# A change to a kernel

A Trainium2 kernel in Tile. Each change is traced through the code before it is run; then its result is given, and at the end why.

## The inputs

From the reference program:

~~~python
D_MODEL = 1024
BATCH = 1
SEQ = 2048
DEPTH = 1
HEAD_DIM = 64
HEADS_PER_GROUP = 8
DILATION_GROUPS = ((128, 1), (512, 4), (2048, 16))
N_GROUPS = len(DILATION_GROUPS)
ATTN_QKV_WIDTH = N_GROUPS * HEADS_PER_GROUP * HEAD_DIM
ATTN_OUT_WIDTH = HEADS_PER_GROUP * HEAD_DIM
BAND_BLOCK = 128
ROPE_THETA = 10000.0
LRU_WIDTH = 1024
LRU_BLOCKS = 16
LRU_BLOCK_WIDTH = LRU_WIDTH // LRU_BLOCKS
CONV_WIDTH = 4
LRU_C = 8.0
N_BRANCHES = 2
SPLIT_SIZES = (ATTN_QKV_WIDTH, ATTN_QKV_WIDTH, ATTN_QKV_WIDTH, ATTN_OUT_WIDTH,
               LRU_WIDTH, LRU_WIDTH, N_BRANCHES * D_MODEL)
IN_WIDTH = sum(SPLIT_SIZES)
SPLIT_POINTS = [int(v) for v in np.cumsum(SPLIT_SIZES)[:-1]]
DEEPNORM_ALPHA = (2.0 * DEPTH) ** 0.25
DEEPNORM_BETA = (8.0 * DEPTH) ** -0.25
LN_EPS = 1e-5
NEG_INF = -1e30
kernel_name = "hybrid_dilated_attn_rglru_deepnorm"
~~~

The reference program's inputs, by name, type and shape:

~~~text
x: float32 [1, 2048, 1024]
w_in: float32 [1, 1024, 9216]
b_in: float32 [1, 9216]
conv_w: float32 [1, 4, 1024]
conv_b: float32 [1, 1024]
lru_wr: float32 [1, 16, 64, 64]
lru_br: float32 [1, 1024]
lru_wi: float32 [1, 16, 64, 64]
lru_bi: float32 [1, 1024]
lru_lambda: float32 [1, 1024]
w_attn_proj: float32 [1, 512, 1024]
w_lru_proj: float32 [1, 1024, 1024]
w_out: float32 [1, 1024, 1024]
b_out: float32 [1, 1024]
ln_gain: float32 [1, 1024]
ln_bias: float32 [1, 1024]
~~~

## The kernel

This version passes the check below. Parts that the changes do not touch are left out, as marked.

~~~python
from contextlib import ExitStack
import concourse.bass as bass
import concourse.tile as tile
from concourse import mybir
from concourse.masks import make_identity
from concourse._compat import with_exitstack
F32 = mybir.dt.float32
F32R = mybir.dt.float32r
AF = mybir.ActivationFunctionType
ALU = mybir.AluOpType
PSUM = bass.MemoryType.PSUM
DRAM = bass.MemoryType.DRAM
P = 128
S = 2048
D = 1024
KT = 8
NCH = 4
CH = 512
HP = 4
NEG = 1e30
ALPHA = 2.0 ** 0.25
EPS = 1e-5
FT_Q, FT_K, FT_V = 0, 12, 24
FT_GA, FT_U, FT_GL, FT_MA, FT_MB = 36, 40, 48, 56, 64
@with_exitstack
def hybrid_block_kernel(ctx: ExitStack, tc: tile.TileContext, a: dict, out: bass.AP):
    nc = tc.nc
    sp, act, dve, pool, pe = nc.sync, nc.scalar, nc.vector, nc.gpsimd, nc.tensor
    def flat(t):
        return t.bitcast(F32)
    dram = ctx.enter_context(tc.tile_pool(name="dram", bufs=1, space=DRAM))
    ga_scr = dram.tile([4 * P, S], F32, name="ga_scr")
    o_scr = [[dram.tile([P, S], F32, name=f"o_scr{g}{hp}") for hp in range(HP)] for g in range(3)]
    st_scr = dram.tile([S, 48], F32, name="st_scr")
    at_scr = dram.tile([4 * P, S], F32, name="at_scr")
    hb_scr = dram.tile([D, S], F32, name="hb_scr")
    mg_scr = dram.tile([2 * D, S], F32, name="mg_scr")
    yb_scr = dram.tile([D, S], F32, name="yb_scr")
    v_scr = [[dram.tile([S, 256], F32, name=f"v_scr{g}{j}") for j in range(2)] for g in range(3)]
    qk_scr = {(n, u): dram.tile([P, S], F32, name=f"{n}_scr{u}") for u in range(12) for n in ("qh", "ql", "k")}
    wl_scr = [dram.tile([P, 7, CH], F32, name=f"wl_scr{p}") for p in range(36)]
    wf_scr = [dram.tile([P, 12, P], F32, name=f"wf_scr{f}") for f in range(8)]
    wo_scr = [dram.tile([P, D], F32, name=f"wo_scr{k}") for k in range(8)]
    u_scr = [dram.tile([P, CH], F32, name=f"u_scr{i}") for i in range(8)]
    cst = ctx.enter_context(tc.tile_pool(name="cst", bufs=1))
    ident = cst.tile([P, P], F32, name="ident")
    make_identity(nc, ident)
    mask = cst.tile([P, 256], F32, name="mask")
    pool.memset(mask, 0.0)
# ... lines 50 to 53 left out
    b72 = cst.tile([P, 72], F32, name="b72")
    act.dma_start(b72, a["b_in"])
    bh = cst.tile([P, 72], F32, name="bh")
    bn = cst.tile([P, 72], F32, name="bn")
    lr = cst.tile([P, 8, 8], F32, name="lr")
    act.dma_start(lr, a["lru_vec"])
    brh = cst.tile([P, 2, 8], F32, name="brh")
    sp2 = cst.tile([P, 8], F32, name="sp2")
    X = ctx.enter_context(tc.tile_pool(name="X", bufs=1))
    def big(slot, shape, dt, name):
        return (Y if slot[0] == "Y" else Z if slot[0] == "Z" else X).tile(shape, dt, name=name, tag=slot)
    now = {"n": 0}
    late, pe_late = [], []
    def later(lag, fn):
        late.append((now["n"] + lag, fn))
    def pe_later(lag, fn):
        pe_late.append((now["n"] + lag, fn))
    def run(queue):
        due = [x for x in queue if x[0] <= now["n"]]
        queue[:] = [x for x in queue if x[0] > now["n"]]
        for _, fn in due:
            fn()
    E = mybir.EngineType
    ctx.enter_context(tc.manual_schedule(engines={E.PE, E.Activation, E.DVE, E.Pool, E.SP}))
    UNIT = {1: "A11", 2: "A12", 3: "S4", 4: "A22", 5: "S1", 6: "S2", 7: "S3"}
    BLK = {1: "B11", 2: "B21", 3: "B22", 4: "T4", 5: "T1", 6: "T2", 7: "T3"}
    XSLOT = {"B11": "X2", "B21": "X3", "T2": "X4", "T3": "X5", "T1": "X1", "T4": "X0", "B12": "X0", "B22": "XA"}
    PLAIN = [(fi, k, c) for c in range(2) for fi in range(2) for k in range(2)]
    MID, EDGE, FIRST = (1, 6, 7, 5, 2, 4, 3), (1, 2, 6, 7, 4, 5, 3), (1, 2, 3, 6, 7, 5, 4)
    stA = ctx.enter_context(ExitStack())
    sl_p = stA.enter_context(tc.tile_pool(name="sl_p", bufs=1))
    ps = stA.enter_context(tc.tile_pool(name="ps", bufs=2, space=PSUM))
    NS, NL = 32, 4
    TRACE = False
    vacant = list(range(NS))
    home = {}
    def take(name, dt=F32R):
        if not vacant:
            raise RuntimeError(f"no slot at {now['n']}: {[x[1].name if hasattr(x[1],'name') else x[1] for x in home.values()]} chains {len(chains)}")
        i = vacant.pop(0)
        t = sl_p.tile([P, CH], dt, tag=f"s{i}", name=name)
        home[id(t)] = (i, t)
        return t
    def give(*ts):
        for t in ts:
            vacant.append(home.pop(id(t))[0])
    def give_sent(*ts):
        for t in ts:
            later(2, lambda t=t: give(t))
    lo_vacant = list(range(NL))
    def take_lo(name):
        i = lo_vacant.pop(0)
        return i, sl_p.tile([P, 2, CH], F32R, tag=f"lo{i}", name=name)
    half_t = cst.tile([P, 1], F32, name="half_t")
    dve.memset(half_t, 0.5)
    one_t = cst.tile([P, 1], F32, name="one_t")
    dve.memset(one_t, 1.0)
    LEN = 2.75
    chains = []
    left = {}
    class Ask:
        def __init__(self, lag=1, need=0, keep=3, cond=None, **eng):
            self.lag, self.need, self.cond, self.eng = lag, need and need + keep, cond, eng
    def spend(**eng):
        for k, v in eng.items():
            left[k] = left.get(k, 0.0) - v
    def start_chain(gen, rank=0):
        chains.append([now["n"], next(gen), gen, now["n"] + rank])
        chains.sort(key=lambda ch: ch[3])
    def run_chains():
        for ch in list(chains):
            while True:
                t, ask, gen, rank = ch
                if now["n"] < t + ask.lag or len(vacant) < ask.need:
                    break
                if ask.cond and not ask.cond():
                    break
                if any(left[e] <= 0 for e in ask.eng):
                    break
                spend(**ask.eng)
                try:
                    ch[:] = [now["n"], next(gen), gen, rank]
# ... lines 136 to 138 left out
    XB = {}
    xr = {}
    def new_block(n):
        XB[n] = big(XSLOT[n], [P, 4, 2, CH], F32R, f"x{n}") if XSLOT[n] != "XA" else \
            sl_p.tile([P, 4, 2, CH], F32R, tag="XA", name=f"x{n}")
    def hi_lo(n, kk, src, eng=dve):
        t = XB[n][:, kk]
        act.activation(t[:, 0], src, AF.Copy)
        eng.tensor_tensor(out=t[:, 1], in0=src, in1=flat(t[:, 0]), op=ALU.subtract)
    def load_raw(b, c, kk, use=""):
        kx = kk + (4 if b[1] == "2" else 0)
        r = xr[use + b, kk] = take(f"x{use}{b}{c}{kk}", F32)
        sp.dma_start(r, a["xT"][:, kx, c * CH:(c + 1) * CH])
    def drop_raw(b, kk):
        give(xr.pop((b, kk)))
    def tt(eng, out, in0, in1, op):
        eng.tensor_tensor(out=out, in0=in0, in1=in1, op=op)
    U, LO, raw = {}, {}, {}
    def load_w(s, n):
        r = raw[s, n] = take(f"w{n}_{s}", F32)
        sp.dma_start(r.rearrange("p (k f) -> p k f", f=P), w_part(s, "A21" if n[0] == "S" else n))
    def w_part(s, n):
        f = plan[s][1][int(n[1]) - 1][0]
        k = 4 * (int(n[2]) - 1)
        return a["w_in"][f, :, k:k + 4, :]
    def added(s, n, x):
        t = raw[s, n].rearrange("p (k f) -> p k f", f=P)
        pool.dma_start(t, w_part(s, x), accum_op=ALU.add)
    def sums(s):
        def add(n, x, y):
            t = raw[s, n] = take(f"{n}_{s}", F32)
            tt(pool if plan[s][0] and n == "S4" else dve, t, raw[s, x], raw[s, y], ALU.add)
        if plan[s][0]:
            add("S1", "A21", "A22")
# ... lines 173 to 179 left out
    def sum3(s):
        t = raw[s, "S3"] = raw.pop((s, "A21"))
        tt(dve, t, t, raw[s, "A11"], ALU.add)
        spend(DVE=.9)
    def prep_w(s, j):
        n = units_of(s)[j]
        r = raw.pop((s, n))
        h = take(f"h{n}_{s}")
        act.activation(h, r, AF.Copy)
# ... lines 189 to 192 left out
        if plan[s][2] is None or not plan[s][0]:
            eng = pool if j % 2 == 0 and s not in (0, 1, len(seq)) else dve
            tt(eng, l, r, flat(h), ALU.subtract)
            if eng is pool:
                spend(POOL=1.55)
            else:
                spend(DVE=.93)
        give(r)
        U[s, n] = (h, l)
        if plan[s][2] and not plan[s][0] and (j % 2 or j == 6):
            jj = j - j % 2
            t = LO[s, j // 2][1][:, 0:j - jj + 1]
            later(2, lambda: sp.dma_start(wl_scr[plan[s][3]][:, jj:j + 1], flat(t)))
    def load_lo(s, j):
        t = LO[s, j // 2] = take_lo(f"l{j}_{s}")
        n = 1 if j == 6 else 2
        sp.dma_start(flat(t[1][:, 0:n]), wl_scr[plan[s][3]][:, j:j + n])
    def units_of(s):
        return ("A11", "A12", "A21", "A22") if plan[s][2] is None else [UNIT[p] for p in plan[s][2]]
    CS = {}
    def blocks(t, g):
        return t.rearrange("p (r j) -> p j r", r=4 if g == 1 else 16)
    def qk_chain(rw, f, c):
# ... lines 216 to 247 left out
        for t, part in ((hi, "qh"), (rp, "ql")):
            dst = qk_scr[part, u]
            if g == 2:
                sp.dma_start(dst.rearrange("p (r i) -> p r i", r=16)[:, :, 32 * c:32 * c + 32],
                             flat(t).rearrange("p (r i) -> p r i", r=16))
            else:
                sp.dma_start(dst[:, c * CH:(c + 1) * CH], flat(t))
        give_sent(hi, rp)
    vs_free = [sl_p.tile([P, 4, P], F32, name=f"vs{j}") for j in range(2)]
    tog = {"n": 0}
    def v_chain(vt, sgn, f, c):
        g, hp = divmod(f - FT_V, 4)
        st = {}
        def turn():
            tp = st["tp"] = ps.tile([P, 4, P], F32, tag="t", name=f"vtp{f}_{c}", bufs=2)
            for b in range(4):
                pe.transpose(tp[:, b, :], flat(vt)[:, b * P:(b + 1) * P], ident)
            give(vt)
        yield Ask(cond=lambda: tog["n"] < 2)
        tog["n"] += 1
        pe_later(2, turn)
        yield Ask(lag=3, cond=lambda: len(vs_free) > 0, ACT=.66)
        vs = vs_free.pop(0)
        act.activation(vs, st["tp"], AF.Copy, scale=sgn)
        tog["n"] -= 1
        yield Ask()
        dst = v_scr[g][hp // 2][c * CH:(c + 1) * CH, (hp % 2) * P:(hp % 2) * P + P]
        sp.dma_start(dst.rearrange("(b p) f -> p b f", p=P), vs)
        vs_free.append(vs)
    def store_chain(t, dst):
        yield Ask()
        sp.dma_start(dst, t)
        give_sent(t)
    def mg_chain(y, sgn, f, c, bank=None):
        i = f - FT_MA
        if bank is None:
            yield Ask(lag=0, ACT=.66)
        act.activation(y, y if bank is None else bank, AF.Tanh, scale=0.5 * sgn, bias=bh[:, f:f + 1])
        if now["n"] >= base[NQ - 1]:
            act.dma_start(mg_scr[i * P:(i + 1) * P, c * CH:(c + 1) * CH], y)
            give(y)
            return
        if base[len(seq) - 2] + 3 <= now["n"] < base[len(seq) + 2]:
            act.dma_start(mg_scr[i * P:(i + 1) * P, c * CH:(c + 1) * CH], y)
            yield Ask()
            give_sent(y)
            return
        yield Ask()
        sp.dma_start(mg_scr[i * P:(i + 1) * P, c * CH:(c + 1) * CH], y)
        give_sent(y)
    def silu_chain(y, sgn, f, c):
        yield Ask(lag=0, ACT=1.32, need=1)
        t = take(f"si{f}_{c}", F32)
        act.activation(t, y, AF.Tanh, scale=0.5 * sgn, bias=bh[:, f:f + 1])
        act.activation(y, y, AF.Identity, scale=0.5 * sgn, bias=bh[:, f:f + 1])
        yield Ask(DVE=.75)
        dve.scalar_tensor_tensor(out=y, in0=t, scalar=1.0, in1=y, op0=ALU.add, op1=ALU.mult)
        give(t)
        cs = slice(c * CH, (c + 1) * CH)
        if f < FT_U:
            i = f - FT_GA
            yield Ask()
            sp.dma_start(ga_scr[i * P:(i + 1) * P, cs], y)
            give_sent(y)
        else:
            i = f - FT_GL
            if c != 1 or i not in put_off:
                GLG[i, c] = y
                return
            yield Ask()
            sp.dma_start(hb_scr[i * P:(i + 1) * P, cs], y)
            give_sent(y)
    lrn = cst.tile([P, 4, 8], F32, name="lrn")
    ubs = sl_p.tile([P, 8, 5, 5], F32, name="ubs")
    hst = sl_p.tile([P, 8, 2], F32, name="hst")
    ub_free = [sl_p.tile([P, CH + 4], F32, name=f"ub{j}") for j in range(3)]
    GLG, GW = {}, {}
    begun, gated, done = ({i: 0 for i in range(8)} for _ in range(3))
    gate = {"busy": False, "live": 0}
    put_off = (0, 2, 4, 6)
    def lru(i, c, ub):
        nm = f"{i}_{c}"
        f = FT_U + i
        if c == 1 and i in put_off:
            yield Ask(lag=0, need=1, keep=1, cond=lambda: len(ub_free) > 1)
            ub = ub_free.pop(0)
            sp.dma_start(ub[:, 3:3 + CH], u_scr[i])
        bring_gw = c in ((0, 1) if i in put_off else (0, 2))
        if bring_gw:
            yield Ask(lag=0, need=1, keep=1)
            gr = take("gr" + nm, F32)
            sp.dma_start(gr[:, 0:P], a["wr"][i])
            sp.dma_start(gr[:, P:2 * P], a["wi"][i])
        if c == 1 and i in put_off:
            yield Ask(lag=4)
        yield Ask(lag=0, need=1, keep=6, cond=lambda: gate["live"] < 2 and begun[i] == c, ACT=1.3, DVE=2.7)
        gate["live"] += 1
        begun[i] += 1
        v = take("v" + nm, F32)
        act.activation(ub[:, 0:3], ubs[:, i, c, 0:3], AF.Copy)
        act.activation(v, ub[:, 0:CH], AF.Identity, scale=lrn[:, 0, i:i + 1], bias=lr[:, 4, i:i + 1])
        for j in range(1, 4):
            dve.scalar_tensor_tensor(out=v, in0=ub[:, j:j + CH], scalar=lrn[:, j, i:i + 1], in1=v,
                                     op0=ALU.mult, op1=ALU.add)
        act.activation(ubs[:, i, c + 1, 0:3], ub[:, CH:CH + 3], AF.Copy)
        ub_free.append(ub)
        if bring_gw:
            yield Ask(ACT=.4, DVE=.4, lag=2, need=1, keep=1)
            w = GW[i] = take("gw" + nm)
            act.activation(w[:, 0:2 * P], gr[:, 0:2 * P], AF.Copy)
            tt(dve, w[:, 2 * P:], gr[:, 0:2 * P], flat(w[:, 0:2 * P]), ALU.subtract)
            give(gr)
        yield Ask(lag=0, cond=lambda: gated[i] == c)
        gw = GW[i].rearrange("p (l j f) -> p l j f", l=2, j=2)
        yield Ask(need=2, keep=1, ACT=.66, DVE=.75)
        vh, vl = take("vh" + nm), take("vl" + nm)
        act.activation(vh, v, AF.Copy)
        tt(dve, vl, v, flat(vh), ALU.subtract)
        yield Ask(lag=2, cond=lambda: not gate["busy"])
        gate["busy"] = True
        pg = []
        def gates():
            for j in range(2):
                g = ps.tile([P, CH], F32, tag="g", name=f"g{j}{nm}", bufs=2)
                pe.matmul(g, gw[:, 0, j], vh, start=True, stop=False)
                pe.matmul(g, gw[:, 0, j], vl, start=False, stop=False)
                pe.matmul(g, gw[:, 1, j], vh, start=False, stop=True)
                pg.append(g)
            give(vh, vl)
            if c in ((0, 3) if i in put_off else (1, 3)):
                give(GW[i])
# ... lines 379 to 403 left out
        h = take("h" + nm, F32)
        dve.tensor_tensor_scan(out=h, data0=tr, data1=s, initial=hst[:, i, 0:1], op0=ALU.mult, op1=ALU.add)
        dve.tensor_copy(hst[:, i, 0:1], h[:, CH - 1:CH])
        done[i] = c + 1
        gate["live"] -= 1
        give(tr, s)
        if c == 1 and i in put_off:
            yield Ask(lag=0, need=1, keep=3)
            g = GLG[i, 1] = take("glg" + nm, F32)
            sp.dma_start(g, hb_scr[i * P:(i + 1) * P, CH:2 * CH])
            yield Ask(lag=2)
        yield Ask(POOL=1.4, cond=lambda: (i, c) in GLG)
        g = GLG.pop((i, c))
        tt(pool, g, g, h, ALU.mult)
        give(h)
# ... lines 419 to 427 left out
    for i in range(8):
        seq += [ug[i], light.pop(0), qk[i], light.pop(0)] if i % 2 else [qk[8 + i // 2], ug[i], light.pop(0), qk[i]]
    seq += light
    plan = []
    for h in range(2):
        for p, (kind, f0, f1) in enumerate(seq):
            plan.append((h, ((f0, kind), (f1, kind)), None if p == 0 else EDGE if p == len(seq) - 1 else FIRST if p == 1 else MID, p, kind))
    NQ = len(plan)
    ticks = [8 if pl[2] is None else 7 for pl in plan]
    base = [sum(ticks[:s]) for s in range(NQ + 1)]
    def total(dst, bank, u, f, sgn, bias):
        if bias:
            b = (b72 if sgn > 0 else bn)[:, f:f + 1]
            dve.scalar_tensor_tensor(out=dst, in0=bank, scalar=b, in1=u, op0=ALU.add, op1=ALU.add)
        else:
            tt(dve, dst, bank, u, ALU.add)
    def result(s, fi, c, bank, u):
        kind = plan[s][4]
# ... lines 446 to 465 left out
        else:
            i = f - FT_U
            if c == 1 and i in put_off:
                y = take("y" + nm, F32)
                total(y, bank, u, f, sgn, True)
                act.activation(ubs[:, i, 2, 0:3], y[:, CH - 3:CH], AF.Copy)
                start_chain(store_chain(y, u_scr[i]))
                return
            ub = ub_free.pop(0)
            total(ub[:, 3:3 + CH], bank, u, f, sgn, True)
            start_chain(lru(i, c, ub), 7 if c % 2 else 0)
    def product(s, j):
        order = plan[s][2]
        if order is None:
            fi, k, c = PLAIN[j]
            n, x, first, last, end = f"A{fi + 1}{k + 1}", XB[f"B{k + 1}{c + 1}"], k == 0, k == 1, c == 1
        else:
            n, x, first, last, end = UNIT[order[j]], XB[BLK[order[j]]], True, True, True
        if first:
            Q["b"] = ps.tile([P, CH], F32, tag="q", name=f"q{j}_{s}", bufs=4)
        bank = Q["b"]
        h, l = U[s, n]
        i = 0
        for kk in range(4):
            ks = slice(kk * P, (kk + 1) * P)
            for w, xx in ((h, 0), (h, 1), (l, 0)):
                pe.matmul(bank, w[:, ks], x[:, kk, xx], start=(first and i == 0), stop=(last and i == 11))
                i += 1
            if i == 6:
                run(pe_late)
        if end:
# ... lines 497 to 499 left out
            if u % 2 or u == 6:
                lo_vacant.append(LO.pop((s, u // 2))[0])
    def evacuate(s, j):
        half, _, order, _, _ = plan[s]
# ... lines 504 to 536 left out
        for n, p in last.items():
            if n in Q and pid in p and all(order.index(x) <= j for x in p):
                give(Q.pop(n))
    Q = {}
    COST = {1: dict(ACT=.66), 2: dict(DVE=.72), 6: dict(DVE=.72), 7: dict(DVE=.72), 5: dict(DVE=1.45), 4: dict(DVE=.72), 3: dict(DVE=.72)}
    events = {}
    def at(t, fn):
        events.setdefault(t, []).append(fn)
    for s in range(1, NQ):
# ... lines 546 to 563 left out
        for j in range(7):
            if plan[s][0] and j % 2 == 0:
                at(t0 + j - 1, lambda s=s, j=j: load_lo(s, j))
            at(t0 + j, lambda s=s, j=j: prep_w(s, j))
    for s, pl in enumerate(plan):
        if pl[0] and pl[4] == "ug":
            i = pl[1][1][0] - FT_U
            if i not in put_off:
                continue
            at(base[s] - 12, lambda i=i: start_chain(lru(i, 1, None)))
    def keep_raw(b, c, kk):
        load_raw(b, c, kk, "c")
    def one_block(b, kk):
        if kk == 0:
            new_block(b)
        hi_lo(b, kk, xr["c" + b, kk])
        spend(ACT=.66, DVE=.72)
    def comb(kk):
        r11, r12, r22 = (xr["c" + b, kk] for b in ("B11", "B12", "B22"))
        tt(dve, r11, r11, r12, ALU.subtract)
        tt(dve, r12, r22, r12, ALU.subtract)
        tt(dve, r22, r11, r22, ALU.add)
        spend(DVE=2.1)
    def comb4(kk):
        tt(dve, xr["cB21", kk], xr["cB22", kk], xr["cB21", kk], ALU.subtract)
        drop_raw("cB22", kk)
        spend(DVE=.7)
    def comb_part(n, kk):
        b = {"T1": "cB11", "T2": "cB22", "T3": "cB12", "T4": "cB21"}[n]
        if kk == 0:
            new_block(n)
        hi_lo(n, kk, xr[b, kk])
        if n != "T2":
            drop_raw(b, kk)
        spend(ACT=.66, DVE=.72)
    K4 = range(4)
    def bring(t, b, c):
        at(t - 3, lambda: [keep_raw(b, c, kk) for kk in K4])
        at(t, lambda: [one_block(b, kk) for kk in K4])
    E0 = base[len(seq)] - 7
    for t, b, c in ((2, "B11", 2), (3, "B21", 2), (6, "B12", 3), (7, "B22", 3)):
        bring(E0 + t, b, c)
    for kk in K4:
        at(E0 + 8 + kk, lambda kk=kk: comb(kk))
# ... lines 608 to 614 left out
    def drop_cs():
        for t in CS[0] + CS[1]:
            give(t)
    def load_cs(half):
        for k in range(2):
            c = 2 * half + k
            CS[k] = (take(f"cos{c}", F32), take(f"sin{c}", F32))
            sp.dma_start(CS[k][0], a["cos"][:, c * CH:(c + 1) * CH])
            sp.dma_start(CS[k][1], a["sin"][:, c * CH:(c + 1) * CH])
# ... lines 624 to 626 left out
    HALF = (slice(0, 64), slice(64, P))
    USLOT = (("X3", "X2"), ("X0", "X4"), ("Y0", "X1"))
    VSLOT = {(0, 0): "X5", (2, 0): "Y1", (1, 0): "Y2", (0, 1): "X5", (2, 1): "Y1", (1, 1): "Y2"}
    units = {}
    def unit(u):
        return (0, 2, 1)[u % 3], u // 3
    def unit_parts(u):
# ... lines 634 to 637 left out
        def k_part(j):
            cols = slice(j * S // 2, (j + 1) * S // 2)
            def split(t):
                K = units[u][1]
                if u == 0:
                    act.activation(K[:, 0, t], flat(K[:, 1, t]), AF.Copy)
                    eng = dve
                else:
                    pool.tensor_copy(K[:, 0, t], flat(K[:, 1, t]))
                    eng = pool
                eng.tensor_tensor(out=K[:, 1, t], in0=flat(K[:, 1, t]), in1=flat(K[:, 0, t]), op=ALU.subtract)
            def fn():
                if j == 0:
                    units[u][1] = big(ks, [P, 2, S], F32R, f"B{u}")
                sp.dma_start(flat(units[u][1][:, 1, cols]), q["k"][:, cols])
                for i in range(2):
                    c0 = (2 * j + i) * CH
                    later(3 + i if u < 2 else 1, lambda c0=c0: split(slice(c0, c0 + CH)))
            return fn
        def q_part(i, n):
            def fn():
                if i == 0:
                    units[u][0] = big(qs, [P, 2, S], F32R, f"A{u}")
                sp.dma_start(flat(units[u][0][:, i]), q[n])
            return fn
        return [k_part(0), k_part(1), q_part(0, "qh"), q_part(1, "ql")]
    VT = {}
    def v_parts(g, j):
        src = v_scr[g][j]
        def part(i):
            def fn():
                if i == 0:
                    VT[g, j] = big(VSLOT[g, j], [P, 16, 256], F32, f"V{g}{j}")
                V = VT[g, j]
                if g == 0:
                    sp.dma_start(V[:, 4 * i:4 * i + 4], src[i * CH:(i + 1) * CH].rearrange("(n p) f -> p n f", p=P))
                elif g == 1:
                    sp.dma_start(V[:, 4 * i:4 * i + 4], src[i * CH:(i + 1) * CH].rearrange("(j r) f -> j r f", r=4))
                else:
                    sp.dma_start(V[:, 4 * i:4 * i + 4], src.rearrange("(i r) f -> i r f", r=16)[:, 4 * i:4 * i + 4])
            return fn
        return [part(i) for i in range(4)]
    def scales():
        lam = lr[:, 7, :]
        yield Ask(lag=1, DVE=.4)
        t = [cst.tile([P, 8], F32, name=f"spt{i}") for i in range(4)]
# ... lines 684 to 701 left out
    def consts():
        dve.tensor_scalar(out=bh, in0=b72, scalar1=0.5, scalar2=None, op0=ALU.mult)
        dve.tensor_scalar(out=bn, in0=b72, scalar1=-1.0, scalar2=None, op0=ALU.mult)
        dve.tensor_scalar(out=brh, in0=lr[:, 5:7, :], scalar1=0.5, scalar2=None, op0=ALU.mult)
        dve.tensor_scalar(out=lrn, in0=lr[:, 0:4, :], scalar1=-1.0, scalar2=None, op0=ALU.mult)
        dve.memset(ubs, 0.0)
        dve.memset(hst, 0.0)
    sp2n = cst.tile([P, 8], F32, name="sp2n")
    left.update(PE=0.0, ACT=0.0, DVE=0.0, POOL=0.0)
# ... lines 711 to 745 left out
    at(10, lambda: start_chain(scales()))
    first, second, third, firstv = unit_parts(0), unit_parts(1), unit_parts(2), v_parts(0, 0)
    low = NS
    where = [(s, j) for s in range(NQ) for j in range(ticks[s])]
    for T, (s, j) in enumerate(where):
        now["n"] = T
        for k in ("PE", "ACT", "DVE", "POOL"):
# ... lines 753 to 755 left out
        product(s, j)
        for fn in events.pop(T, []):
            fn()
        run(late)
        run_chains()
        if s == NQ - 1:
            for fn in ((), first[:2], first[2:], second[:2], firstv, second[2:], ())[j]:
                fn()
        evacuate(s, j)
# ... lines 765 to 781 left out
    at_p = stB.enter_context(tc.tile_pool(name="at_p", bufs=2, reuse_waits="tile"))
    Y = stB.enter_context(tc.tile_pool(name="Y", bufs=1, reuse_waits="tile"))
    aps = stB.enter_context(tc.tile_pool(name="aps", bufs=2, space=PSUM, reuse_waits="tile"))
    def prev(g, n):
        if g == 0:
            return n - 1 if n >= 1 else None
        if g == 1:
            return n - 4 if n >= 4 else None
        return None
    st = {}
    sta, ot = {}, {}
    def first(i, j):
        u, q = divmod(i, 4)
        g, _ = unit(u)
        return 0 if prev(g, 4 * q + j) is not None else P
    def scores(i):
        u, q = divmod(i, 4)
        g, _ = unit(u)
        A, B = units[u]
        if q == 0:
            sta[u] = at_p.tile([P, 16, 4], F32, tag="sta", name=f"sta{u}", bufs=3)
            ot[u] = at_p.tile([P, S], F32, tag="ot", name=f"ot{u}")
        for w in range(2):
            s = st["s", i, w] = [aps.tile([P, 2, 256], F32, tag="s", name=f"s{i}{w}{h}", bufs=4) for h in range(2)]
            for j in range(2):
                n = 4 * q + 2 * w + j
                lo = first(i, 2 * w + j)
                for x, y in ((0, 0), (1, 0), (0, 1)):
                    for h, hs in enumerate(HALF):
                        K = B[hs, y]
                        if g == 2:
                            k = K.rearrange("p (c r j) -> p r c j", c=4, r=16)[:, n]
                        elif lo:
                            k = K[:, n * P:(n + 1) * P]
                        elif g == 0:
                            k = K[:, (n - 1) * P:(n + 1) * P]
                        else:
                            c, r = divmod(n, 4)
                            k = K[:, (c - 1) * CH:(c + 1) * CH].rearrange("p (c r j) -> p r c j", c=2, r=4)[:, r]
                        pe.matmul(s[h][:, j, lo:256], A[hs, x, n * P:(n + 1) * P], k, start=(x + y == 0), stop=(y == 1))
    def peak(i, j, h):
        u, q = divmod(i, 4)
        lo = first(i, j)
        if h == 0:
            st["p", i, j] = at_p.tile([P, 2, 256], F32, tag="p", name=f"p{i}{j}", bufs=8)
        dve.tensor_tensor_reduce(out=st["p", i, j][:, h, lo:256], in0=st["s", i, j // 2][h][:, j % 2, lo:256],
                                 in1=mask[:, lo:256], scale=1.0, scalar=3e38, op0=ALU.add, op1=ALU.min,
                                 accum_out=sta[u][:, 4 * q + j, h:h + 1])
    def expo(i, j, h):
        u, q = divmod(i, 4)
        p = st["p", i, j][:, h, first(i, j):256]
        s = sta[u][:, 4 * q + j]
        act.activation(p, p, AF.Exp, scale=-1.0, bias=s[:, h:h + 1], accum_out=s[:, 2 + h:3 + h])
    def turn(i, j):
        p = st.pop(("p", i, j))
        pt = st["t", i, j] = aps.tile([P, 4, P], F32, tag="t", name=f"pt{i}{j}", bufs=3)
        for h in range(2):
            for x in range(first(i, j) // P, 2):
                pe.transpose(pt[:, 2 * h + x, :], p[:, h, x * P:(x + 1) * P], ident)
    def bring(i, j, eng):
        dst, src = at_p.tile([P, 4, P], F32, tag="pt", name=f"ptb{i}{j}", bufs=5), st["t", i, j]
        st["t", i, j] = dst
        if first(i, j):
            dst, src = (t.rearrange("p (h x) f -> p h x f", x=2)[:, :, 1, :] for t in (dst, src))
        if eng is act:
            act.activation(dst, src, AF.Copy)
        else:
            dve.tensor_copy(dst, src)
    def values(i):
        u, q = divmod(i, 4)
        g, hp = unit(u)
        V = VT[g, hp // 2]
        o = st["o", i] = aps.tile([P, 4, P], F32, tag="o", name=f"o{i}", bufs=1)
        for j in range(4):
            ptb = st.pop(("t", i, j))
            n = 4 * q + j
            for x in range(first(i, j) // P, 2):
                for h, hs in enumerate(HALF):
                    v0 = P * (hp % 2) + 64 * h
                    pe.matmul(o[hs, j, :], V[:, n if x else prev(g, n), v0:v0 + 64], ptb[:, 2 * h + x, :],
                              start=(x == first(i, j) // P), stop=(x == 1))
    def leave(i):
        u, q = divmod(i, 4)
        g, hp = unit(u)
        o, t = st.pop(("o", i)), ot[u]
        cs = slice(q * CH, (q + 1) * CH)
        if g == 0:
            dve.tensor_copy(t[:, cs].rearrange("p (b q) -> p b q", b=4), o)
        elif g == 1:
            dve.tensor_copy(t[:, cs].rearrange("p (j r) -> p j r", r=4), o.rearrange("p r j -> p j r"))
        else:
            dve.tensor_copy(t.rearrange("p (j r) -> p j r", r=16)[:, :, 4 * q:4 * q + 4], o.rearrange("p r j -> p j r"))
        if g < 2:
            later(1, lambda: sp.dma_start(o_scr[g][hp][:, cs], t[:, cs]))
        elif q == 3:
            later(1, lambda: sp.dma_start(o_scr[g][hp], t))
        if q == 3:
            f0 = 4 * (3 * hp + g)
            dst = st_scr[:, f0:f0 + 4]
            if g == 0:
                later(1, lambda: sp.dma_start(dst.rearrange("(n q) f -> q n f", q=P), sta[u]))
            elif g == 2:
                later(1, lambda: sp.dma_start(dst.rearrange("(q n) f -> q n f", q=P), sta[u]))
            else:
                for c in range(4):
                    later(1, lambda c=c: sp.dma_start(dst[c * CH:(c + 1) * CH].rearrange("(q r) f -> q r f", r=4),
                                                      sta[u][:, 4 * c:4 * c + 4]))
    WL, WA, WO, HH, AT = {}, {}, {}, {}, {}
    def split(h, l, scale=None, eng=dve):
        r = flat(l)
        if scale is None:
            act.activation(h, r, AF.Copy)
            eng.tensor_tensor(out=l, in0=r, in1=flat(h), op=ALU.subtract)
        else:
            act.activation(h, r, AF.Copy, scale=scale)
            dve.scalar_tensor_tensor(out=l, in0=r, scalar=scale, in1=flat(h), op0=ALU.mult, op1=ALU.subtract)
    def prep_wl(f, lag):
        if f % 2 == 0:
            WL["t"] = big(("X2", "X5", "X0", "X1")[f // 2], [P, 2, 2, 8, P], F32R, f"wl{f}")
        t = WL[f] = WL["t"][:, f % 2]
        for j in range(2):
            ks = slice(4 * j, 4 * j + 4)
            sp.dma_start(flat(t[:, 1, ks]), wf_scr[f][:, 4 + 4 * j:8 + 4 * j])
            later(lag, lambda ks=ks: split(t[:, 0, ks], t[:, 1, ks], 0.5))
    def load_h(c, k, lag):
        if k % 4 == 0:
            HH["t"] = big((("X3", "X4"), ("Z0", "Z1"))[c % 2][k // 4], [P, 4, 2, CH], F32R, f"h{c}{k}")
        t = HH[c, k] = HH["t"][:, k % 4]
        sp.dma_start(flat(t[:, 1]), hb_scr[k * P:(k + 1) * P, c * CH:(c + 1) * CH])
        def parts():
            if c:
                split(t[:, 0], t[:, 1])
            else:
                pool.tensor_copy(t[:, 0], flat(t[:, 1]))
                pool.tensor_tensor(out=t[:, 1], in0=flat(t[:, 1]), in1=flat(t[:, 0]), op=ALU.subtract)
        later(lag, parts)
    NG = 48
    for fn in v_parts(2, 0) + third:
        fn()
    VORD = {1: (1, 0), 16: (0, 1), 20: (2, 1), 24: (1, 1)}
    loads = []
    for i in range(NG + 2):
        u = i // 4
        on, off = i < NG, 0 < i <= NG
        run(late)
        if i in VORD:
            loads += v_parts(*VORD[i])
        if i % 4 == 0 and 1 <= u <= 9:
            loads += unit_parts(u + 2)
        for _ in range(2):
            if loads:
                loads.pop(0)()
        if on:
            scores(i)
        if i > 1:
            leave(i - 2)
        if off:
            expo(i - 1, 3, 0)
            expo(i - 1, 3, 1)
        if on:
            peak(i, 0, 0)
            peak(i, 0, 1)
            expo(i, 0, 0)
            peak(i, 1, 0)
        if off:
            turn(i - 1, 0)
            bring(i - 1, 0, act)
            turn(i - 1, 1)
            bring(i - 1, 1, dve)
        if on:
            expo(i, 0, 1)
            peak(i, 1, 1)
            peak(i, 2, 0)
        if off:
            turn(i - 1, 2)
            bring(i - 1, 2, act)
        if on:
            expo(i, 1, 0)
        if off:
            turn(i - 1, 3)
            bring(i - 1, 3, act if i % 2 and u % 3 != 1 else dve)
            values(i - 1)
        if on:
            peak(i, 2, 1)
            peak(i, 3, 0)
            peak(i, 3, 1)
            expo(i, 1, 1)
            expo(i, 2, 0)
            expo(i, 2, 1)
        if i in (41, 42):
            prep_wl(i - 41, 4)
        if 44 <= i < 48:
            load_h(0, 2 * (i - 44), 1)
            load_h(0, 2 * (i - 44) + 1, 1)
        if i in (46, 47):
            prep_wl(i - 44, 4)
        now["n"] += 1
    now["n"] += 9
    run(late)
    for f in range(4, 8):
        prep_wl(f, f - 3)
    stB.close()
    Z = ctx.enter_context(tc.tile_pool(name="Z", bufs=1, reuse_waits="tile"))
    rc_p = ctx.enter_context(tc.tile_pool(name="rc_p", bufs=4, reuse_waits="tile"))
    fp = ctx.enter_context(tc.tile_pool(name="fp", bufs=2, space=PSUM, reuse_waits="tile"))
    stC = ctx.enter_context(ExitStack())
    cb_p = stC.enter_context(tc.tile_pool(name="cb_p", bufs=2, reuse_waits="tile"))
    wt_p = stC.enter_context(tc.tile_pool(name="wt_p", bufs=1, reuse_waits="tile"))
    def gt(name):
        return rc_p.tile([P, CH], F32, tag="gt", name=name)
    W = {}
    def load_stats():
        W["s"] = wt_p.tile([P, 16, 48], F32, name="stats")
        sp.dma_start(W["s"], st_scr.rearrange("(b p) f -> p b f", p=P))
        sel = W["sel"] = wt_p.tile([P, 12, 2, 64], F32R, name="sel")
        pool.memset(flat(sel), 1.0)
        for sgn in (1, -1):
            pool.affine_select(out=sel, in_=flat(sel), pattern=[[-4 * sgn, 12], [-2 * sgn, 2], [0, 64]],
                               compare_op=ALU.is_ge, fill=0.0, base=0 if sgn > 0 else 1, channel_multiplier=sgn)
    def weigh():
        v = W["s"].rearrange("p b (k g f) -> p (b k) g f", g=3, f=4)
        w = wt_p.tile([P, 64, 3, 2], F32, name="wgt")
        M = wt_p.tile([P, 64, 2], F32, name="wmx")
        hl = W["hl"] = wt_p.tile([P, 928], F32R, name="whl")
        m = [v[:, :, g, 0:2] for g in range(3)]
        dve.memset(flat(hl[:, 768:]), 0.0)
        dve.tensor_tensor(out=M, in0=m[0], in1=m[1], op=ALU.min)
        dve.tensor_tensor(out=M, in0=M, in1=m[2], op=ALU.min)
        for g in range(3):
            dve.tensor_tensor(out=w[:, :, g], in0=M, in1=m[g], op=ALU.subtract)
        act.activation(w, w, AF.Exp)
        def norm():
            for g in range(3):
                dve.tensor_tensor(out=v[:, :, g, 0:2], in0=w[:, :, g], in1=v[:, :, g, 2:4], op=ALU.mult)
            dve.tensor_tensor(out=M, in0=m[0], in1=m[1], op=ALU.add)
            dve.tensor_tensor(out=M, in0=M, in1=m[2], op=ALU.add)
            dve.reciprocal(out=M, in_=M)
            for g in range(3):
                dve.tensor_tensor(out=w[:, :, g], in0=w[:, :, g], in1=M, op=ALU.mult)
            p = hl[:, 0:768].rearrange("p (k g h e) -> p k g h e", g=3, h=2, e=2)
            act.activation(p[..., 0], w, AF.Copy)
            dve.tensor_tensor(out=p[..., 1], in0=w, in1=flat(p[..., 0]), op=ALU.subtract)
        later(1, norm)
    def spread(c):
        tp = fp.tile([P, 4, P], F32, tag="ct", name=f"wtp{c}", bufs=1)
        for b in range(4):
            k = 48 * (4 * c + b)
            pe.transpose(tp[:, b, :], flat(W["hl"][:, k:k + P]), ident)
        wt = W[c] = wt_p.tile([P, CH], F32R, tag="wT", name=f"wT{c}", bufs=2)
        act.activation(wt.rearrange("p (b q) -> p b q", b=4), tp, AF.Copy)
    def combine(c, hp):
        cs = slice(c * CH, (c + 1) * CH)
        nm = f"{c}{hp}"
        oc = cb_p.tile([P, 4, CH], F32, tag="oc", name="oc" + nm)
# ... lines 1036 to 1038 left out
        def mix():
            for g in range(3):
                bc = fp.tile([P, CH], F32, tag="z", name=f"bc{nm}{g}", bufs=3)
                pe.matmul(bc, W["sel"][:, 3 * hp + g].rearrange("p h d -> p (h d)"), W[c], start=True, stop=True)
                dve.tensor_tensor(out=oc[:, g], in0=oc[:, g], in1=bc, op=ALU.mult)
            for g in (1, 2):
                pool.tensor_tensor(out=oc[:, 0], in0=oc[:, 0], in1=oc[:, g], op=ALU.add)
            pool.tensor_tensor(out=oc[:, 3], in0=oc[:, 0], in1=oc[:, 3], op=ALU.mult)
            later(1, lambda: sp.dma_start(at_scr[hp * P:(hp + 1) * P, cs], oc[:, 3]))
        pe_later(1, mix)
    def prep_wa(f, lag):
        if f % 4 == 0:
            WA["t"] = big(("X3", "X4")[f // 4], [P, 4, 2, 4, P], F32R, f"wa{f}")
        t = WA[f] = WA["t"][:, f % 4]
        sp.dma_start(flat(t[:, 1]), wf_scr[f][:, 0:4])
        later(lag, lambda: split(t[:, 0], t[:, 1], 0.5))
    def load_wo(k):
        if k % 2 == 0:
            WO["t"] = big(("Z2", "X5", "X0", "X1")[k // 2], [P, 2, 2, D], F32R, f"wo{k}")
        WO[k] = WO["t"][:, k % 2]
        for j in range(2):
            cs = slice(j * CH, (j + 1) * CH)
            sp.dma_start(flat(WO[k][:, 1, cs]), wo_scr[k][:, cs])
    def split_wo(k, j):
        cs = slice(j * CH, (j + 1) * CH)
        split(WO[k][:, 0, cs], WO[k][:, 1, cs])
    def load_at(c, k, lag):
        if k == 0:
            AT[c] = big("X2", [P, 4, 2, CH], F32R, f"at{c}")
        t = AT[c]
        sp.dma_start(flat(t[:, k, 1]), at_scr[k * P:(k + 1) * P, c * CH:(c + 1) * CH])
        later(lag, lambda: split(t[:, k, 0], t[:, k, 1]))
    cmb = {4 + (3 * i) // 2: divmod(i, 4) for i in range(16)}
    wo = [(k, j) for k in range(4) for j in range(2)] + [(4, 0), (5, 0), (4, 1), (5, 1), (6, 0), (7, 0), (6, 1), (7, 1)]
    GB = {}
    def load_gb(n):
        c, f = divmod(n, 8)
        GB[n] = gt(f"gB{n}")
        sp.dma_start(GB[n], mg_scr[D + f * P:D + (f + 1) * P, c * CH:(c + 1) * CH])
    def yb_job(n):
# ... lines 1079 to 1083 left out
        yb = fp.tile([P, CH], F32, tag="y", name=f"yb{c}{f}", bufs=4)
        for k in range(8):
            xx = HH[c, k]
            pe.matmul(yb, WL[f][:, 0, k], xx[:, 0], start=(k == 0), stop=False)
            pe.matmul(yb, WL[f][:, 0, k], xx[:, 1], start=False, stop=False)
            pe.matmul(yb, WL[f][:, 1, k], xx[:, 0], start=False, stop=(k == 7))
            if k == 3:
                run(pe_late)
        gb = GB.pop(n)
        dve.scalar_tensor_tensor(out=gb, in0=gb, scalar=1.0, in1=yb, op0=ALU.add, op1=ALU.mult)
        later(1, lambda: sp.dma_start(yb_scr[f * P:(f + 1) * P, cs], gb))
        now["n"] += 1
    YG = {}
    def load_ya(i):
        c, f = divmod(i, 8)
        cs = slice(c * CH, (c + 1) * CH)
        YG[i] = gt(f"gA{i}"), rc_p.tile([P, CH], F32, tag="rc", name=f"ybr{i}")
        sp.dma_start(YG[i][0], mg_scr[f * P:(f + 1) * P, cs])
        sp.dma_start(YG[i][1], yb_scr[f * P:(f + 1) * P, cs])
    load_gb(0)
    load_gb(1)
    for n in range(32):
# ... lines 1106 to 1117 left out
        for k in range(1 if 16 <= n < 20 else 2 if n >= 30 else 0):
            later(0, lambda q=wo.pop(0): split_wo(*q))
        yb_job(n)
        if n >= 30:
# ... lines 1122 to 1139 left out
    vx_p = ctx.enter_context(tc.tile_pool(name="vx_p", bufs=1, reuse_waits="tile"))
    vec = []
    def load_vec(j):
        vec.append(vx_p.tile([P, D], F32, name=f"vec{j}"))
        sp.dma_start(vec[j], a["vecs"][j:j + 1, :].broadcast_to([P, D]))
    epst = cst.tile([P, 1], F32, name="epst")
    dve.memset(epst, EPS)
    ME, XR, MS = {}, {}, {}
    def ya_job(i):
        c, f = divmod(i, 8)
        if i + 3 < 32:
            load_ya(i + 3)
        ga, yb = YG.pop(i)
        ya = fp.tile([P, CH], F32, tag="y", name=f"ya{c}{f}", bufs=4)
        for k in range(4):
            xx = AT[c][:, k]
            pe.matmul(ya, WA[f][:, 0, k], xx[:, 0], start=(k == 0), stop=False)
            pe.matmul(ya, WA[f][:, 0, k], xx[:, 1], start=False, stop=False)
            pe.matmul(ya, WA[f][:, 1, k], xx[:, 0], start=False, stop=(k == 3))
        if f == 0:
            ME[c] = big(("Z0", "Z1")[c % 2], [P, 8, CH], F32, f"me{c}")
        dve.scalar_tensor_tensor(out=ga, in0=ga, scalar=1.0, in1=ya, op0=ALU.add, op1=ALU.mult)
        pool.tensor_tensor(out=ME[c][:, f], in0=ga, in1=yb, op=ALU.add)
    def load_xr(tt):
        XR[tt] = vx_p.tile([P, D], F32, tag="x", name=f"x{tt}", bufs=3)
        sp.dma_start(XR[tt], a["x"][tt * P:(tt + 1) * P, :])
    def split_m(tt, ks=slice(0, 8)):
        c, b = divmod(tt, 4)
        m = ME[c][:, ks, b * P:(b + 1) * P]
        if ks.start == 0:
            MS[tt] = tuple(vx_p.tile([P, 8, P], F32R, tag=t, name=f"{t}{tt}", bufs=2) for t in ("mh", "ml"))
        mh, ml = (t[:, ks] for t in MS[tt])
        act.activation(mh, m, AF.Copy)
        dve.tensor_tensor(out=ml, in0=m, in1=flat(mh), op=ALU.subtract)
    def out_job(tt):
        rows = slice(tt * P, (tt + 1) * P)
        x = XR.pop(tt)
        dve.scalar_tensor_tensor(out=x, in0=x, scalar=ALPHA, in1=vec[0], op0=ALU.mult, op1=ALU.add)
        mh, ml = MS.pop(tt)
        last = tt == 15
        parts = [slice(0, CH), slice(CH, CH + 256), slice(CH + 256, D)] if last else [slice(0, CH), slice(CH, D)]
        zz = [fp.tile([P, CH], F32, tag="z", name=f"z{tt}{n}", bufs=3)[:, 0:hs.stop - hs.start] for n, hs in enumerate(parts)]
        for k0, k1 in ((0, 6), (6, 8)) if tt == 0 else ((0, 8),) if tt % 4 else ((0, 7), (7, 8)):
            for z, hs in zip(zz, parts):
                for k in range(k0, k1):
                    w = WO[k]
                    pe.matmul(z, mh[:, k], w[:, 0, hs], start=(k == 0), stop=False)
                    pe.matmul(z, mh[:, k], w[:, 1, hs], start=False, stop=False)
                    pe.matmul(z, ml[:, k], w[:, 0, hs], start=False, stop=(k == 7))
        if tt + 1 < 16:
            load_xr(tt + 1)
            split_m(tt + 1, slice(0, 8 if (tt + 1) % 4 else 7))
        st_ = cst.tile([P, 4, 6], F32, tag="st", name=f"st{tt}", bufs=2)
        n = 0
        for z, hs in zip(zz, parts):
            dve.tensor_tensor(out=x[:, hs], in0=x[:, hs], in1=z, op=ALU.add)
            step = 256 if last else CH
            for q in range(hs.start, hs.stop, step):
                dve.bn_stats(out=st_[:, n, :], in_=x[:, q:q + step])
                n += 1
        mv = cst.tile([P, 4], F32, tag="mv", name=f"mv{tt}", bufs=2)
        dve.bn_aggr(out=mv[:, 0:2], in_=st_[:, 0:n])
        act.activation(mv[:, 2:3], mv[:, 1:2], AF.Sqrt, bias=epst)
        halves = (slice(0, CH), slice(CH, D))
        def centre(hs):
            dve.scalar_tensor_tensor(out=x[:, hs], in0=x[:, hs], scalar=mv[:, 0:1], in1=vec[1][:, hs],
                                     op0=ALU.subtract, op1=ALU.mult)
        centre(halves[0])
# ... lines 1208 to 1211 left out
        dve.tensor_tensor(out=mv[:, 2:3], in0=mv[:, 2:3], in1=mv[:, 3:4], op=ALU.mult)
        for hs, eng in zip(halves, (sp, act) if last else (act, act)):
            if hs.start:
                centre(hs)
            dve.scalar_tensor_tensor(out=x[:, hs], in0=x[:, hs], scalar=mv[:, 2:3], in1=vec[2][:, hs],
                                     op0=ALU.mult, op1=ALU.add)
            eng.dma_start(out[rows, hs], x[:, hs])
    for i in range(8):
        run(late)
        ya_job(i)
        split_wo(*wo.pop(0))
        if i in (3, 5, 7):
            load_vec((i - 3) // 2)
# ... lines 1225 to 1232 left out
    def bring_at(c):
        if c < NCH:
            for k in range(4):
                load_at(c, k, 1)
# ... lines 1237 to 1257 left out
    def ft(v):
        return v.reshape(8, P).T
    def blockdiag(w):
        z = np.zeros((8, P, P), w.dtype)
        for g in range(16):
            f, e = divmod(g, 2)
            z[f, 64 * e:64 * e + 64, 64 * e:64 * e + 64] = w[g]
        return z
# ... lines 1266 to 1282 left out
def kernel(**inputs):
# ... lines 1284 to 1288 left out
    lay = _layout(inputs)
    arrays, aps = {}, {}
    for name, v in lay.items():
        arrays[f"in_{name}_dram"] = v
        aps[name] = nc.dram_tensor(f"in_{name}_dram", v.shape, _mybir.dt.from_np(v.dtype), kind="ExternalInput").ap()
    out = nc.dram_tensor("out_0_dram", (S, D), _mybir.dt.float32, kind="ExternalOutput").ap()
    with _tile.TileContext(nc) as tc:
        hybrid_block_kernel(tc, aps, out)
    r = _run(nc, [arrays], core_ids=[0])
    return r.results[0]["out_0_dram"].reshape(1, S, D)
~~~

## The check

Each version is built for the chip and then run in the instruction-level simulator with its race detector on. The run must end, and the outputs must be finite and agree with the reference within bounds. A version can fail by a data race, a semaphore race, a deadlock, NaN or inf, wrong values, a read of memory that it has not written, or a refusal by the build. The simulator fills memory that was never written with NaN and refuses most reads of bytes that still belong to an earlier tile. Tile gives a tile its slot at its first write; tiles of one tag take their slots in the order in which the code first writes them, while other ready work may be reordered; a deadlock over slots is found when the kernel is built.

## Change 1, to the kernel above

~~~diff
--- before.py
+++ after.py
@@ -319,7 +319,7 @@
             give_sent(y)
     lrn = cst.tile([P, 4, 8], F32, name="lrn")
     ubs = sl_p.tile([P, 8, 5, 5], F32, name="ubs")
-    hst = sl_p.tile([P, 8, 2], F32, name="hst")
+    hst = sl_p.tile([P, 8, 4], F32, name="hst")
     ub_free = [sl_p.tile([P, CH + 4], F32, name=f"ub{j}") for j in range(3)]
     GLG, GW = {}, {}
     begun, gated, done = ({i: 0 for i in range(8)} for _ in range(3))
@@ -832,17 +832,25 @@
         p = st["p", i, j][:, h, first(i, j):256]
         s = sta[u][:, 4 * q + j]
         act.activation(p, p, AF.Exp, scale=-1.0, bias=s[:, h:h + 1], accum_out=s[:, 2 + h:3 + h])
-    def turn(i, j):
-        p = st.pop(("p", i, j))
-        pt = st["t", i, j] = aps.tile([P, 4, P], F32, tag="t", name=f"pt{i}{j}", bufs=3)
-        for h in range(2):
+    def turn(i, w):
+        js = (2 * w, 2 * w + 1)
+        pp = [st.pop(("p", i, j)) for j in js]
+        t = st["t", i, w] = [aps.tile([P, 2, 2, P], F32, tag="t", name=f"pt{i}{w}{h}", bufs=4) for h in range(2)]
+        for j in js:
             for x in range(first(i, j) // P, 2):
-                pe.transpose(pt[:, 2 * h + x, :], p[:, h, x * P:(x + 1) * P], ident)
-    def bring(i, j, eng):
-        dst, src = at_p.tile([P, 4, P], F32, tag="pt", name=f"ptb{i}{j}", bufs=5), st["t", i, j]
-        st["t", i, j] = dst
-        if first(i, j):
-            dst, src = (t.rearrange("p (h x) f -> p h x f", x=2)[:, :, 1, :] for t in (dst, src))
+                for k in range(2):
+                    for h in range(2):
+                        r = HALF[(h + k) % 2]
+                        pe.transpose(t[h][:, j % 2, x, r], pp[j % 2][r, h, x * P:(x + 1) * P], ident[r, r])
+    def bring(i, w, h, eng):
+        src = st["t", i, w][h]
+        dst = at_p.tile([P, 2, 2, P], F32, tag="pt", name=f"ptb{i}{w}{h}", bufs=6)
+        st["t", i, w][h] = dst
+        lo = [first(i, 2 * w + j) // P for j in range(2)]
+        if lo[1]:
+            dst, src = (t[:, :, 1, :] for t in (dst, src))
+        else:
+            dst, src = (t.rearrange("p j x q -> p (j x) q")[:, lo[0]:, :] for t in (dst, src))
         if eng is act:
             act.activation(dst, src, AF.Copy)
         else:
@@ -851,15 +859,16 @@
         u, q = divmod(i, 4)
         g, hp = unit(u)
         V = VT[g, hp // 2]
-        o = st["o", i] = aps.tile([P, 4, P], F32, tag="o", name=f"o{i}", bufs=1)
+        o = st["o", i] = aps.tile([P, 4, P], F32, tag="t", name=f"o{i}", bufs=4)
         for j in range(4):
-            ptb = st.pop(("t", i, j))
+            ptb = st["t", i, j // 2]
             n = 4 * q + j
             for x in range(first(i, j) // P, 2):
                 for h, hs in enumerate(HALF):
                     v0 = P * (hp % 2) + 64 * h
-                    pe.matmul(o[hs, j, :], V[:, n if x else prev(g, n), v0:v0 + 64], ptb[:, 2 * h + x, :],
+                    pe.matmul(o[hs, j, :], V[:, n if x else prev(g, n), v0:v0 + 64], ptb[h][:, j % 2, x, :],
                               start=(x == first(i, j) // P), stop=(x == 1))
+        del st["t", i, 0], st["t", i, 1]
     def leave(i):
         u, q = divmod(i, 4)
         g, hp = unit(u)
@@ -939,33 +948,28 @@
             expo(i - 1, 3, 0)
             expo(i - 1, 3, 1)
         if on:
-            peak(i, 0, 0)
-            peak(i, 0, 1)
-            expo(i, 0, 0)
+            for h in range(2):
+                peak(i, 0, h)
+                expo(i, 0, h)
             peak(i, 1, 0)
+            peak(i, 1, 1)
         if off:
             turn(i - 1, 0)
-            bring(i - 1, 0, act)
-            turn(i - 1, 1)
-            bring(i - 1, 1, dve)
-        if on:
-            expo(i, 0, 1)
-            peak(i, 1, 1)
-            peak(i, 2, 0)
-        if off:
-            turn(i - 1, 2)
-            bring(i - 1, 2, act)
+            bring(i - 1, 0, 0, act)
+            bring(i - 1, 0, 1, dve)
         if on:
             expo(i, 1, 0)
+            expo(i, 1, 1)
+            peak(i, 2, 0)
+            peak(i, 2, 1)
         if off:
-            turn(i - 1, 3)
-            bring(i - 1, 3, act if i % 2 and u % 3 != 1 else dve)
+            turn(i - 1, 1)
+            bring(i - 1, 1, 0, act)
+            bring(i - 1, 1, 1, dve)
             values(i - 1)
         if on:
-            peak(i, 2, 1)
             peak(i, 3, 0)
             peak(i, 3, 1)
-            expo(i, 1, 1)
             expo(i, 2, 0)
             expo(i, 2, 1)
         if i in (41, 42):
~~~

### Trace

1. Hunks in order.
- Hunk 1: `hst` grows from [P,8,2] to [P,8,4] in `sl_p` (SBUF).
- Hunk 2, `turn`: takes a pair `w` of blocks, allocates two PSUM tiles [P,2,2,P] under tag "t" (bufs 3 to 4), and splits each transpose into two 64-row halves with `ident[r, r]`.
- Hunk 2, `bring`: one copy per (w,h); SBUF tag "pt" goes from bufs 5 to 6, shape [P,2,2,P].
- Hunk 3, `values`: `o` moves from tag "o" (bufs 1) into tag "t" (bufs 4); the rhs becomes `ptb[h][:, j % 2, x, :]`.
- Hunk 4: new order of peak, expo, turn, bring and values in the loop.

2. `hst`. The printed uses are `hst[:, i, 0:1]` and `dve.memset(hst, 0.0)`, which covers the whole tile. Growth is 64 bytes a partition. Parts of `lru` are left out; a wider last dimension keeps every earlier index in range.

3. Space. Tag "s": [P,2,256] fp32 = 2048 B, one bank, 4 bufs. Tag "t": 2·2·128·4 = 2048 B, and `o` is 4·128·4 = 2048 B, one bank, 4 bufs. That gives 4+4 = 8 banks; before it was 4+3+1 = 8. It fits. Tag "pt" in SBUF grows by one tile, 2 KiB a partition; the total cannot be formed from the printed lines.

4. Transpose operands. The input `pp[..][r, h, x*P:(x+1)*P]` is [64 partitions, 128]. The output `t[h][:, j%2, x, r]` is [128, 64] fp32 in PSUM. The identity `ident[r, r]` is a 64×64 diagonal block starting at the same partition as the input, 0 or 64. The contraction runs over 64 partitions, M = 128, N = 64. The output column offset is 0 or 256 B, so it is aligned. Over k = 0, 1 both halves are written for each h, so the transposed values are complete. A transpose overwrites, and nothing accumulates in these tiles.

5. Row tiles. The Trainium skill, "TensorE: Matmul & The Clock Gate", states that the row position follows the operands' start partition, and that matmuls in distinct row groups run concurrently. So r = 0:64 and r = 64:128 are different row tiles. Issue order for one (j,x), with `r = HALF[(h + k) % 2]`:
- k=0,h=0: bank t[0], rows 0:64
- k=0,h=1: bank t[1], rows 64:128
- k=1,h=0: bank t[0], rows 64:128
- k=1,h=1: bank t[1], rows 0:64

The next (j,x) starts again with t[0], rows 0:64. Neighbouring instructions differ in both bank and row tile. But bank t[0] receives rows 0:64 as the first instruction and rows 64:128 as the third, each over all 128 partitions, hence all four quadrants.

6. Is that pair ordered? The Trainium skill, "PSUM — Partial Sum Buffer", says different row tiles may not access one bank at the same time and that software must synchronise them. It reports an error or silently wrong results for two such writes into one bank × quadrant, and says the rule goes by bank, not by address, so disjoint columns do not help. The two instructions write different bytes (`[..., 0:64]` and `[..., 64:128]`), so no data dependency links them. Tile gives two TensorE instructions queue order only. Matmuls start and end in program order, but a later one in another row group may start before an earlier one ends. Instruction 3 shares its rows with instruction 2, which may in practice delay it, but that is neither a semaphore nor a stated guarantee that instruction 1 has finished writing its bank. No printed line puts a wait between instructions 1 and 3.

7. Comparison with `scores`. There `s[h]` is written only from `A[hs, ...]` with the same h, so each row tile has a PSUM tile of its own. The new `turn` indexes the tile by head h and the row tile by `(h + k) % 2`, so every "t" tile gets both row tiles. The old `turn` used full 128-row transposes, where the question did not arise. The first occurrence is `turn(0, 0)` at i = 1, j = 0, x = 1 (`first` = P for n = 0, g = 0): an unordered PSUM bank conflict on t[0], and likewise on t[1] between instructions 2 and 4.

8. `bring` reads. For g=0, q=0: w=0 has lo = [1,0], so the slice `[:, 1:, :]` of (j x) covers (0,1), (1,0), (1,1), exactly what `turn` wrote. For w=1, lo = [0,0], all four. For g=1, q=0 and for g=2, lo = [1,1], so `[:, :, 1, :]` reads x=1 only. For g=1, q≥1, lo = [0,0]. The case [0,1] never occurs. `values` loops x from `first // P`, and reads only copied parts. The two copies of one w run on act and dve but read different banks.

9. Slots of tag "t". Each trip allocates five tiles: pt w0h0, w0h1, w1h0, w1h1, o. With 4 slots:
- i=1: the four pt tiles fill the slots; o(0) needs a release, which comes with `bring(0,0,0)`, traced earlier.
- i=2: `leave(0)` is traced before `turn(1,0)` and frees o(0). All pt tiles of the previous trip were freed by their brings. Two pt tiles, two more, then o(1) waits on `bring(1,0,0)`.
- i=48 and 49: turn(47,·), values(47), leave(46) at 48 and leave(47) at 49.

Every release comes from an instruction earlier in program order, so no cycle forms.

10. Tag "p", bufs 8. At trip i, p(i-1,0..3) are live; peak(i,0) and peak(i,1) make 6; `turn(i-1,0)` frees 2; peak(i,2) makes 5; `turn(i-1,1)` frees 2; peak(i,3) makes 4. The maximum is 6. Tag "pt": four per trip, freed by `values` in the same trip, within 6. Tag "s": the four tiles of trip i-1 are all read by peaks inside trip i-1, before `scores(i)`.

11. Exp before transpose. expo(i,0), (i,1) and (i,2) run in trip i, and expo(i,3) runs at the start of trip i+1, ahead of `turn(i,0)` and `turn(i,1)`. Each peak precedes its expo, so `sta` minima exist when they are read as bias. `leave(i-2)` stores `sta[u]` after expo(i-2,3) of the previous trip. All sixteen peak and expo calls per group remain.

12. `o` in a shared slot. Its matmuls use full 128-row operands; the two heads write partitions 0:64 and 64:128, which are different quadrants. Each group opens with `start` at its first x and closes at x=1 before the next j starts in that quadrant, so leftover written-bits are cleared. `leave` reads all four j, all of which are written.

13. Weighing. Space, slots, written-before-read and values all close. The one open fault is steps 5 to 7: two row tiles write the same PSUM bank and quadrants with only queue order and one intervening transpose between them, on every trip from i = 1 to 48. The residual doubt is whether a wait is added across row tiles, or whether the intervening instruction counts as ordering; the printed lines show neither. A build refusal of the 64-row transpose is possible but less likely. The forecast is a PSUM bank conflict, reported as a data race.

Verdict before the run: it fails with a data race (chance of passing: 36 in 100).

### Result

The version failed with a data race.

~~~text
PsumBankConflict: PSUM bank conflict (core 0): PE WRITE(pt000_14459) and the earlier PE WRITE(pt000_14459) both use PSUM bank 4, partitions 0-31, and nothing orders them: the earlier instruction is PE instruction #6505 and engine PE is only synchronized with PE instructions through #6480. PSUM collision: two Tensor Engine matmuls from different row tiles (stationary operands at SBUF partitions 0 and 64, tiling mode 64x128) write the same PSUM bank quadrant (partitions 0-127 and 0-127) without ordering. The PE array runs different row tiles of one tiling mode concurrently; on trn2 this is NRT error 1004 (PSUM_COLLISION) at 4 or more fp32 columns per matmul and silently wrong sums at 1-2 columns.
Prior Instruction I-14461 :  PE Matmult wait:S[Activation_49]>=1268 out=[dt.float32@pt000_14459_set+128:[[512, 128], [1, 64]]] in=[dt.float32@ident_180_set:[[128, 64], [1, 64]], dt.float32@p00_14392_set+128:[[512, 64], [1, 128]]] start_tensor_calc=True stop_tensor_calc=True is_transpose=True tile_size=(64, 128) tile_position=(0, 0) 
Current Instruction I-14463 :  PE Matmult out=[dt.float32@pt000_14459_set+192:[[512, 128], [1, 64]]] in=[dt.float32@ident_180_set+8256:[[128, 64], [1, 64]], dt.float32@p00_14392_set+32896:[[512, 64], [1, 128]]] start_tensor_calc=True stop_tensor_calc=True is_transpose=True tile_size=(64, 128) tile_position=(64, 0) 
~~~

## Trying a fix

Steps 5 to 7 found this: I-14461 and I-14463 are instructions 1 and 3 of step 5, both writing `pt000`, bank 4, from row tiles 0 and 64. A repair must index each PSUM tile by row half, and here `values` reads that layout.

~~~diff
--- before.py
+++ after.py
@@ -841,6 +841,7 @@
                 for k in range(2):
                     for h in range(2):
-                        r = HALF[(h + k) % 2]
-                        pe.transpose(t[h][:, j % 2, x, r], pp[j % 2][r, h, x * P:(x + 1) * P], ident[r, r])
+                        y = (h + k) % 2
+                        r = HALF[y]
+                        pe.transpose(t[y][:, j % 2, x, HALF[h]], pp[j % 2][r, h, x * P:(x + 1) * P], ident[r, r])
     def bring(i, w, h, eng):
         src = st["t", i, w][h]
@@ -864,9 +865,10 @@
             ptb = st["t", i, j // 2]
             n = 4 * q + j
-            for x in range(first(i, j) // P, 2):
-                for h, hs in enumerate(HALF):
-                    v0 = P * (hp % 2) + 64 * h
-                    pe.matmul(o[hs, j, :], V[:, n if x else prev(g, n), v0:v0 + 64], ptb[h][:, j % 2, x, :],
-                              start=(x == first(i, j) // P), stop=(x == 1))
+            for y, r in enumerate(HALF):
+                for x in range(first(i, j) // P, 2):
+                    for h, hs in enumerate(HALF):
+                        v0 = P * (hp % 2) + 64 * h
+                        pe.matmul(o[hs, j, r], V[:, n if x else prev(g, n), v0:v0 + 64], ptb[y][:, j % 2, x, hs],
+                                  start=(x == first(i, j) // P), stop=(x == 1))
         del st["t", i, 0], st["t", i, 1]
     def leave(i):
~~~

Each transpose tile now receives one row tile only, so queue order suffices. Its last 128 columns hold two heads of 64 queries, and `bring` copies them unchanged. `values` issues two 64-column matmuls for each former one; each query half closes its sum over `x` before the next `start`. Tile shapes, slots and banks stay the same. The remaining risk is a second fault hidden behind the first, perhaps at a left-out line. Chance of passing: 85 in 100.

The patched version passed the check.

The run confirms that one row tile for each transpose tile clears the conflict, and that the check finds no second fault behind it; the patched version was not run on a chip. The patch cures the fault and keeps the paired half-row transposes, but `values` now issues twice as many matmuls, each of 64 columns. "A repair must index each PSUM tile by row half" is too strong: a wait between the two writes would also order them.

## Why change 1 failed

The rule that decides the case comes from the Trainium skill, "PSUM — Partial Sum Buffer": different row tiles of one tiling mode may not write one bank quadrant unordered, even at disjoint columns.

The original `turn` used full 128-row transposes with `ident`, and `scores` gives each half its own `s[h]`.

At 64 fp32 columns, the message gives error 1004 on trn2 when such writes overlap. Whether the transpose between them hides the overlap on a chip was not run.

The trace in hindsight. Steps 5 to 7 decided it: they named t[0] and the first and third transposes of `turn(0, 0)`, the pair in the message.

One sentence of step 5 is false: "Neighbouring instructions differ in both bank and row tile". The second and third transposes both use rows 64:128, and the fourth shares rows 0:64 with the next first one. Step 6 has it right.

The result settles the doubts of step 13: no wait was added, the check did not count the intervening transpose as ordering, and the build accepted the 64-row transpose. Step 2 rested partly on left-out lines of `lru`; step 3 could not form the SBUF total, which the build accepted.

To carry over. When a change splits matmuls or transposes into operands that start at different partitions, list for each PSUM tile the start partitions of its writers' SBUF operands. Two row tiles of one tiling mode on one bank quadrant need separate PSUM tiles, or a wait or an explicit drain between the writes; disjoint columns and an interleaved issue order are not enough.
